# A change to a kernel

A Trainium2 kernel in Tile. Each change is traced through the code before it is run; then its result is given, and at the end why.

## The inputs

From the reference program:

~~~python
D_MODEL = 1024
BATCH = 1
SEQ = 512
DEPTH = 2
GRID_W = 64
CTX_LEN = 256
ROPE_THETA = 10000.0
NORM_EPS = 1e-6
NEG_INF = -1e30
BLOCK = 128
WINDOW = 128
A_HEADS = 8
A_KV_HEADS = 2
A_HEAD_DIM = 64
B_HEADS = 4
B_QK_DIM = 64
B_V_DIM = 2 * B_QK_DIM
A_Q_W = A_HEADS * A_HEAD_DIM
A_KV_W = A_KV_HEADS * A_HEAD_DIM
B_QK_W = B_HEADS * 2 * B_QK_DIM
B_V_W = B_HEADS * B_V_DIM
AB_Q_W = A_Q_W + B_QK_W
AB_IN_W = AB_Q_W + 2 * A_KV_W + B_QK_W + B_V_W
AB_OUT_W = A_Q_W + B_V_W
C_HEADS = 16
C_Q_LORA = 384
C_KV_LORA = 256
C_NOPE = 64
C_ROPE = 32
C_V = 64
C_IN_W = C_Q_LORA + C_KV_LORA + C_ROPE
C_OUT_W = C_HEADS * C_V
FFN_HIDDEN = ((8 * D_MODEL + 3 * 256 - 1) // (3 * 256)) * 256
N_EVEN = (DEPTH + 1) // 2
N_ODD = DEPTH // 2
F32 = jnp.float32
kernel_name = 'hybrid_dit_swa_diff_mla_prefix'
_drawn_inputs = setup_inputs
def setup_inputs(seed: int = 0) -> dict:
    key = jax.random.key(seed)
    ks = jax.random.split(key, 20)
    def nrm(k, shape, scale):
        return jax.random.normal(k, shape, F32) * scale
    d = D_MODEL
    return {
        'x': nrm(ks[0], (BATCH, SEQ, d), 1.0),
        'c': nrm(ks[1], (BATCH, d), 1.0),
        'ctx': nrm(ks[2], (BATCH, CTX_LEN, d), 1.0),
        'c_ctx': nrm(ks[3], (d,), 1.0),
        'ada_w': nrm(ks[4], (DEPTH, d, 6 * d), 0.5 * d ** -0.5),
        'ada_b': nrm(ks[5], (DEPTH, 6 * d), 0.01),
        'norm_g': 1.0 + nrm(ks[6], (DEPTH, 4, d), 0.05),
        'ffn_w13': nrm(ks[7], (DEPTH, d, 2 * FFN_HIDDEN), d ** -0.5),
        'ffn_w2': nrm(ks[8], (DEPTH, FFN_HIDDEN, d), FFN_HIDDEN ** -0.5),
        'ab_w_in': nrm(ks[9], (N_EVEN, d, AB_IN_W), d ** -0.5),
        'ab_w_out': nrm(ks[10], (N_EVEN, AB_OUT_W, d), AB_OUT_W ** -0.5),
        'ab_sink': nrm(ks[11], (N_EVEN, A_HEADS), 0.5),
        'diff_lambda': nrm(ks[12], (N_EVEN, 4, B_QK_DIM), 0.1),
        'diff_subln_g': 1.0 + nrm(ks[13], (N_EVEN, B_V_DIM), 0.05),
        'mla_w_in': nrm(ks[14], (N_ODD, d, C_IN_W), d ** -0.5),
        'mla_q_norm_g': 1.0 + nrm(ks[15], (N_ODD, C_Q_LORA), 0.05),
        'mla_kv_norm_g': 1.0 + nrm(ks[16], (N_ODD, C_KV_LORA), 0.05),
        'mla_wq_b': nrm(ks[17], (N_ODD, C_Q_LORA, C_HEADS * (C_NOPE + C_ROPE)), C_Q_LORA ** -0.5),
        'mla_wkv_b': nrm(ks[18], (N_ODD, C_KV_LORA, C_HEADS * (C_NOPE + C_V)), C_KV_LORA ** -0.5),
        'mla_w_out': nrm(ks[19], (N_ODD, C_OUT_W, d), C_OUT_W ** -0.5),
    }
def setup_inputs(seed=0):
    import zlib
    import numpy as np
    out = dict(_drawn_inputs(seed))
    spreads = {}
    factors = {'ab_sink': 55.296,
     'diff_lambda': 3.827,
     'diff_subln_g': 3.257,
     'mla_q_norm_g': 8.0,
     'mla_kv_norm_g': 3.924}
    for name, (base, spread) in spreads.items():
        noise = np.random.default_rng([zlib.crc32(name.encode()), seed]).standard_normal(out[name].shape)
        drawn = base * np.exp(spread * noise) if base else spread * noise
        out[name] = jnp.asarray(drawn.astype(out[name].dtype))
    for name, factor in factors.items():
        out[name] = (out[name] * factor).astype(out[name].dtype)
    return out
~~~

## The kernel

This version passes the check below. Parts that the changes do not touch are left out, as marked.

~~~python
from contextlib import ExitStack
import numpy as np
import concourse.bass as bass
import concourse.tile as tile
from concourse import mybir
F32 = mybir.dt.float32
F32R = mybir.dt.float32r
BF16 = mybir.dt.bfloat16
AF = mybir.ActivationFunctionType
ALU = mybir.AluOpType
AX = mybir.AxisListType
PSUM = bass.MemoryType.PSUM
DRAM = bass.MemoryType.DRAM
P = 128
D = 1024
NK = D // P
NX = 512
NC = 256
NT = NX + NC
HID = 2816
NF = HID // P
EPS = 1e-6
LAM0 = 0.2
MLA_SCALE = 96 ** -0.5
def pack_cols(inp):
    parts, at, off = [], {}, 0
# ... lines 27 to 29 left out
        at[name] = (off, a.shape[1])
# ... lines 31 to 41 left out
    return np.concatenate(parts, axis=1), at
def pack_weights(inp):
    parts, at, off = [], {}, 0
# ... lines 45 to 48 left out
        at[name] = (off, a.shape[1])
# ... lines 50 to 74 left out
    for i in range(8):
        put(f"qn{i}", wq[:, 2 * i:2 * i + 2, 0:64].reshape(384, 128))
        put(f"kn{i}", wkv[:, 2 * i:2 * i + 2, 0:64].reshape(256, 128))
    for i in range(4):
        put(f"qr{i}", wq[:, 4 * i:4 * i + 4, 64:96].reshape(384, 128))
        put(f"kv{i}", wkv[:, 4 * i:4 * i + 4, 64:128].reshape(256, 256))
    return np.concatenate(parts), at
# ... lines 82 to 88 stand in the diff
        j = d % ax
# ... lines 90 to 96 stand in the diff
    top = ExitStack()
    def pool(stack, name, bufs=1, side="left", **kw):
        return stack.enter_context(tc.tile_pool(name=name, bufs=bufs, side=side, reuse_waits="tile", **kw))
    def psum(stack, name, side="left"):
        return stack.enter_context(tc.tile_pool(name=name, bufs=1, side=side, space=PSUM, reuse_waits="tile"))
    def sub(out, a, hi):
        nc.vector.tensor_sub(out, a, hi.bitcast(F32))
    def scale_by(out, a, s):
        nc.gpsimd.tensor_scalar(out, a, s, 1.0, op0=ALU.mult, op1=ALU.mult)
    def move(out, in_):
        nc.sync.dma_start(out.bitcast(F32), in_.bitcast(F32))
    cst = pool(top, "cst")
    tiny = pool(top, "tiny", bufs=3)
    wst = pool(top, "wst")
    dram = top.enter_context(tc.tile_pool(name="dram", bufs=1, space=DRAM))
# ... lines 112 to 118 left out
    def col(name):
        a, n = cat[name]
        return cols[:, a:a + n]
# ... lines 122 to 153 left out
        def __init__(self, *parts):
            self.slots = [(pl, n) for pl, n in parts for _ in range(n)]
            self.at = {}
        def tile(self, shape, dt, tag, name):
            i = self.at[tag] = self.at.get(tag, -1) + 1
            pl, n = self.slots[i % len(self.slots)]
            return pl.tile(shape, dt, tag=tag, name=name, bufs=n)
    def load(src, width, ring=None):
        st = (ring or stage).tile([P, 1024], F32, tag="wst", name="wst")
# ... lines 163 to 166 left out
        h = wp.tile([P, width], F32R, tag="wh", name="wh")
# ... lines 168 to 172 left out
    def packed(name, ring=None):
        off, width = wat[name]
        return load(d["wpk"][off:off + P * width].rearrange("(p w) -> p w", p=P), width, ring)
    def unit(wp, name):
        return split(wp, packed(name))
# ... lines 178 to 184 left out
    def mm3(terms, outs, n):
        for _ in mm3_steps(terms, outs, n):
            pass
    def ada_round(l, r, bank, sbt, ring=None):
# ... lines 189 to 198 left out
        tp = bank()
# ... lines 200 to 202 left out
        dst = mods[l][:, 16 * r:16 * r + 16, :].rearrange("p (q b) s -> p q b s", q=4)
# ... lines 204 to 218 left out
        for _ in range(n):
            if next(gen, gen) is gen:
                break
    def gate_rows(l, i, s, ps, dst, tag="nt"):
# ... lines 223 to 229 left out
        nc.scalar.activation(junk, src, AF.Square, scale=float(width) ** -0.5, accum_out=ss)
# ... lines 231 to 241 left out
    def norm_mod(xt, xn, l, i, s, ps, tag, dst, done=None):
        r = rstd2(xt, "no")
        nc.scalar.mul(xn[:, 0:512], xt[:, 0:512], r)
        nc.vector.tensor_scalar(xn[:, 512:D], xt[:, 512:D], r, None, op0=ALU.mult)
        for j in range(2):
            tp = ps.tile([P, 512], F32, tag=tag, name="ntp")
            for b in range(4):
                nc.tensor.transpose(tp[:, P * b:P * b + P], xn[:, P * (4 * j + b):P * (4 * j + b) + P], ident)
            h = dst(j)
            a = amod[l][i][:, 4 * j:4 * j + 4, s].unsqueeze(2).to_broadcast([P, 4, P])
            b = mods[l][:, 24 * i + 4 * j:24 * i + 4 * j + 4, s].unsqueeze(2).to_broadcast([P, 4, P])
            nc.vector.tensor_mul(h, tp.rearrange("p (k t) -> p k t", k=4), a)
            nc.gpsimd.tensor_add(h, h, b)
            if done:
                done(j, h)
    def into(hT, c0):
        def done(j, h):
            oh = hT[0][:, 4 * j:4 * j + 4, c0:c0 + P]
            nc.scalar.copy(oh, h)
            sub(hT[1][:, 4 * j:4 * j + 4, c0:c0 + P], h, oh)
        return done
    def residual(y, xt, gg, t):
        r = rstd2(y, "re")
        for j, eng in enumerate((nc.gpsimd, nc.vector)):
            c = slice(512 * j, 512 * j + 512)
            nc.vector.scalar_tensor_tensor(t[:, c], y[:, c], r, gg(j), op0=ALU.mult, op1=ALU.mult)
            eng.tensor_add(xt[:, c], xt[:, c], t[:, c])
    xd = [[dram.tile([P, D], F32, tag=f"xd{i}_{t}", name=f"xd{i}_{t}") for t in range(6)] for i in range(3)]
    def x_in(t):
# ... lines 271 to 281 stand in the diff
            return hT[0][:, k, 0:NX], hT[1][:, k, 0:NX]
        def c(k):
            return hT[0][:, k, NX:NT], hT[1][:, k, NX:NT]
        return x, c
    def ktiles(hl, w=P):
        return lambda k: (hl[0][:, w * k:w * k + w], hl[1][:, w * k:w * k + w])
    def make_hT(pl, n=NT):
        return [pl.tile([P, NK, n], F32R, tag=f"hT{i}", name=f"hT{i}") for i in range(2)]
    class PS:
        def __init__(self, pl, bufs):
            self.pl, self.bufs = pl, bufs
        def tile(self, shape, dt, tag, name):
            return self.pl.tile(shape, dt, tag=tag, name=name, bufs=self.bufs[tag])
    s_l0 = ExitStack()
    qo = pool(s_l0, "qo")
    QO = qo.tile([P, 8, NT], F32, tag="QO", name="QO")
# ... lines 298 to 315 left out
    def shift_tile():
        return tb.tile([P, NX], F32, tag="ropesh", name="ropesh", bufs=1)
    def blocks(name, scale=None):
        st = packed(name)
        w = st.shape[1] // 2
        res = []
        for j in range(2):
            h, l = (wring.tile([P, 512], F32R, tag=x, name=x)[:, 0:w] for x in ("wh", "wl"))
# ... lines 324 to 335 left out
    with s_n:
# ... lines 337 to 339 left out
            xt = tn.tile([P, D], F32, tag="xt", name="xt", bufs=6)
# ... lines 341 to 345 left out
                st = ring_n.tile([P, 1024], F32, tag="wst", name="wst")
# ... lines 347 to 374 left out
        for t, xt in enumerate(xts):
            nc.scalar.mul(xt, xt, rstd(xt, D, junk, "st"))
            for j in range(2):
                tp = psn.tile([P, 512], F32, tag="nt", name="ntp")
# ... lines 379 to 382 left out
        first = [blocks("k0"), blocks("q0", 0.125)]
# ... lines 384 to 388 left out
    for nm, i in (("KS", 0), ("VA", 0), ("VB", 0), ("VB", 1), ("KS", 1), ("KS", 2), ("KS", 3), ("KS", 4)):
# ... lines 390 to 395 left out
    s_p2 = ExitStack()
    qsp = pool(s_p2, "qs")
    tabs = tb.tile([P, 2, NX], F32, tag="tabs", name="tabs")
    nc.sync.dma_start(tabs, d["tabs"][:, 0:2, :])
    def feat(w):
        big = bigs.tile([P, 1024], F32, tag="big", name="fps")
# ... lines 402 to 417 stand in the diff
            nc.scalar.copy(kb[64:128, c], src[64:128])
            sub(ka[64:128, c], src[0:64], ka[0:64, c])
# ... lines 420 to 426 stand in the diff
        idx = [(u, j) for u, c in enumerate(per) for j in range(c)]
        def mov(k):
            u, j = idx[k]
            return tuple(slabs[u][m][:, width * j:width * j + width] for m in range(2))
        return lambda ps: mm3(lambda k: (src[0][:, k, P * t:P * t + P], src[1][:, k, P * t:P * t + P]), [(ps, mov)], n)
    ada = ada_round(0, 1, lambda: ps1.tile([P, 512], F32, tag="nt", name="ada"), shift_tile, ring_x)
    steps(keys(0, first[0]), 99)
# ... lines 434 to 437 left out
    acc = [b[:, c:c + 384] for b in (bigs.tile([P, 1024], F32, tag="big", name="vps") for _ in range(2)) for c in (0, 512)]
    acc += [ps1.tile([P, 512], F32, tag="sm", name="vps")[:, 0:384] for _ in range(2)]
# ... lines 440 to 450 left out
        pa = acc[t][:, 0:128].rearrange("p (g d) -> p g d", g=2)
# ... lines 452 to 456 left out
        ps = ps1.tile([P, 512], F32, tag="sm", name="vps")
# ... lines 458 to 465 left out
    pa = pool(s_a, "p_a")
    ps2 = PS(psum(s_a, "ps_tp"), {"tp": 2})
    nlam = ctile([P, 1], "nlam")
    lamv = pa.tile([P, 4, 64], F32, tag="p", name="lamv", bufs=3)
    nc.sync.dma_start(lamv.rearrange("p a b -> p (a b)"), d["diff_lambda"].to_broadcast([P, 256]))
    lp = pa.tile([P, 2, 64], F32, tag="p", name="lp", bufs=3)
    nc.vector.tensor_mul(lp, lamv[:, 0:4:2, :], lamv[:, 1:4:2, :])
    le = small("le", 2)
    nc.vector.reduce_sum(le, lp, axis=AX.X)
    nc.scalar.activation(le, le, AF.Exp)
# ... lines 476 to 488 stand in the diff
        for n, (o, m) in enumerate(extra):
            nc.tensor.matmul(o, identb, m, start=False, stop=(n == len(extra) - 1))
    def exp_max(ps, p, total, tag="mx"):
        mx = small(tag)
        nc.vector.reduce_max(mx, ps, axis=AX.X, negate=True)
        nc.scalar.activation(p, ps, AF.Exp, bias=mx, accum_out=total)
    def softmax(ps, p):
        sm = small("sum")
# ... lines 497 to 501 left out
        tp = ps.tile([P, 512], F32, tag="tp", name="tp")
# ... lines 503 to 516 left out
    def head_a(h, q):
# ... lines 518 to 520 left out
        for sc in sct:
# ... lines 522 to 546 left out
                    tp = ps2.tile([P, 512], F32, tag="tp", name="tp")
# ... lines 548 to 564 left out
        t2 = soft(2)
# ... lines 566 to 570 left out
        pc = pa.tile([P, 644], F32, tag="p", name="pc", bufs=3)
# ... lines 572 to 578 left out
        pv = ps2.tile([P, 512], F32, tag="tp", name="pva")
# ... lines 580 to 591 left out
        tp = ps2.tile([P, 512], F32, tag="tp", name="tp")
# ... lines 593 to 597 left out
        pv = ps2.tile([P, 512], F32, tag="tp", name="pva")
        for c in range(2):
            for n in range(2):
                nc.tensor.matmul(pv[:, 0:NC], va[4 + c], hl[n][:, 256 * c:256 * c + 256],
                                 start=(c == 0 and n == 0), stop=(c == 1 and n == 1))
        fold(pv, NC, QO[r0:r0 + 64, h // 2, NX:NT], r0)
        yield
    def head_b(h, qs):
        s1 = tiny.tile([P, 8], F32, tag="s1", name="s1", bufs=2)
        def combine(p1, p2, t, s2):
# ... lines 608 to 615 stand in the diff
            k0 = NX if pr == 2 else 0
            pts = []
            for t in (2 * pr, 2 * pr + 1):
# ... lines 619 to 643 left out
        ms = ps2.tile([P, 512], F32, tag="tp", name="ms")
# ... lines 645 to 660 left out
    def rest():
        for i in range(4):
            yield from keys(1 + i)
            yield from queries(4 + i)
# ... lines 665 to 687 left out
    pb = pool(s_p2, "p_b", side="right")
# ... lines 689 to 692 left out
           for x in ada_round(l, r, lambda: ps2.tile([P, 512], F32, tag="tp", name="ada"),
                              lambda: pb.tile([P, 512], F32, tag="adasb", name="adasb", bufs=1)))
# ... lines 695 to 697 left out
        for _ in range(3):
# ... lines 699 to 703 left out
    for _ in prev:
# ... lines 705 to 715 left out
        b11, b21 = H[:, 0:4, P * t:P * t + P], H[:, 4:8, P * t:P * t + P]
        b12, b22 = H[:, 0:4, P * t + 256:P * t + 384], H[:, 4:8, P * t + 256:P * t + 384]
# ... lines 718 to 728 left out
        t2 = one(4, b22, t1, nc.vector)
        one(6, b21, t2, nc.vector)
    def out_proj(l, src, names, xsrc, xdst, T, order, stack, g0=None):
# ... lines 732 to 735 left out
            oh = to.tile([P, NK, P], F32R, tag="oh", name="oh")
# ... lines 737 to 752 left out
                ps = pso.tile([P, 512], F32, tag="sm", name="dps")
# ... lines 754 to 762 left out
        for t in order:
            s = int(t >= 4)
            xt = to.tile([P, D], F32, tag="xt", name="xt")
            nc.sync.dma_start(xt, xsrc(t))
            oh, ol = stationary(t) if ahead is None else ahead
            ahead = None
            y = pso.tile([P, 1024], F32, tag="big", name="y")
# ... lines 770 to 777 left out
            xn = to.tile([P, D], F32, tag="xn", name="xn")
            residual(y, xt, lambda j: gg[:, 512 * j:512 * j + 512], xn)
            nc.sync.dma_start(xdst(t), xt)
            if not s:
                norm_mod(xt, xn, l, 1, 0, pso, "nt", lambda j: src[:, 4 * j:4 * j + 4, P * t:P * t + P])
                if t < 2:
                    wino_first(src, T, t)
                else:
                    wino_rest(src, T, t - 2, to)
# ... lines 787 to 795 stand in the diff
            pl = self.tp if tag in ("yc", "S", "nh", "yx") else self.wp if tag in ("wh", "wl") else self.fp
            return pl.tile(shape, dt, tag=tag, name=tag, bufs=bufs)
        def block(self, src):
            h, l = (self.t([P, 512], x, self.nw, F32R)[:, 0:src.shape[1]] for x in ("wh", "wl"))
            nc.scalar.copy(h, src)
            sub(l, src, h)
            return h, l
        def down_blocks(self, p):
# ... lines 804 to 822 stand in the diff
                for n in range(2):
                    y = self.ps.tile([P, 512], F32, tag="y", name="y")
                    mm3(lambda k: tuple(acts[k][m][:, P * t:P * t + P] for m in range(2)),
                        [(y, lambda k: w2[k][n])], 2)
                    ya = yacc[:, t, 512 * n:512 * n + 512]
                    if p == 0:
                        nc.scalar.copy(ya, y)
                    else:
                        nc.vector.tensor_add(ya, y, ya)
                if p == NF // 2 - 1:
                    tail(t)
        def tail(self, s, yacc, xsrc, finish):
            gate = self.t([P, D], "S", 3)
            gg = [gate[:, 512 * j:512 * j + 512] for j in range(2)]
            gate_rows(self.l, 1, s, self.ps, lambda j: gg[j], "B")
            def one(t):
                if self.l and t > 1:
                    xt = load(xsrc(t), D)
                else:
                    xt = self.t([P, D], "S", 3)
                    nc.sync.dma_start(xt, xsrc(t))
# ... lines 844 to 852 stand in the diff
                    for j, (x, m) in enumerate(((w[0], 0), (w[0], 1), (w[1], 0))):
                        nc.tensor.matmul(ps, x, T[m][:, i, k, :], start=(start and k == 0 and j == 0),
                                         stop=(stop and k == 3 and j == 2), skip_group_check=True)
            def copy(ps):
                e = self.t([P, 256], "E", 6)
                nc.scalar.copy(e, ps)
                return e
            def matrix(nm, p, out):
                ua, ub = (packed(f"{nm}{self.l}_{f}") for f in (2 * p, 2 * p + 1))
                a11, a12 = ua[:, 0:512], ua[:, 512:1024]
                a21, a22 = ub[:, 0:512], ub[:, 512:1024]
                s13 = self.t([P, 1024], "S", 3)
                s24 = self.t([P, 1024], "S", 3)
                s1, s3, s2, s4 = s13[:, 0:512], s13[:, 512:1024], s24[:, 0:512], s24[:, 512:1024]
# ... lines 867 to 870 left out
                pa, pb, pc = (self.ps.tile([P, 512], F32, tag=x, name=x)[:, 0:256] for x in "ABC")
# ... lines 872 to 877 left out
                b22 = self.block(a22)
# ... lines 879 to 883 left out
                out(0, 1, pc, e2)
                product(pa, self.block(s3), 5, False)
                out(1, 1, pa, e5)
                def last():
                    product(pa, b22, 6, False)
                    out(1, 0, pa, None)
# ... lines 890 to 896 stand in the diff
                        nc.scalar.activation(o, ps, AF.Silu)
                    else:
                        nc.vector.tensor_add(o, ps, e)
                        nc.scalar.activation(o, o, AF.Silu)
                def up(i, n, ps, e, g=g):
                    o = g[i][:, 256 * n:256 * n + 256]
                    if e is None:
                        nc.vector.tensor_mul(o, ps, o)
                    else:
                        nc.vector.tensor_add(e, ps, e)
                        nc.gpsimd.tensor_mul(o, o, e)
# ... lines 908 to 926 stand in the diff
                for f in (2 * p, 2 * p + 1):
                    pss = []
                    for nm, tag in (("g", "A"), ("u", "C")):
                        u = packed(f"{nm}{self.l}_{f}")
                        w = [self.block(u[:, 512 * j:512 * j + 512]) for j in range(2)]
                        ps = self.ps.tile([P, 512], F32, tag=tag, name="cg")[:, 0:256]
                        mm3(lambda k: tuple(w[k // 4][m][:, P * (k % 4):P * (k % 4) + P] for m in range(2)),
                            [(ps, lambda k: (hc[0][:, k, :], hc[1][:, k, :]))], NK)
                        pss.append(ps)
                    a = self.t([P, 256], "g", 5)
                    nc.scalar.activation(a, pss[0], AF.Silu)
                    nc.vector.tensor_mul(a, pss[1], a)
# ... lines 939 to 951 stand in the diff
        return [pl.tile([P, NK, n], F32R, tag=f"{tag}{m}", name=f"h{m}") for m in range(2)]
    s_t = ExitStack()
    tpool = pool(s_t, "T", side="right")
    T = make_T(tpool, 7)
    s_o = ExitStack()
    out_proj(0, QO, d["ab_w_out"], x_in, lambda t: xd[0][t], T, (0, 1, 2, 3, 4, 5), s_o)
    s_o.close()
    s_l0.close()
    cpool = pool(s_t, "hc", side="right")
    s_f = ExitStack()
# ... lines 962 to 975 stand in the diff
        if not hx3:
            for m in range(2):
                h = tpool.tile([P, 7 * 1024], F32R, tag=f"T{m}", name=f"hx{m}")
# ... lines 979 to 1022 stand in the diff
                st = packed(f"mkv{i}")
                h, l = (w[:, 288 * a:288 * b] for w in wkv)
# ... lines 1025 to 1032 stand in the diff
                    st = packed(f"mq{k // 2}")
                w = fc.block(st[:, 384 * (k % 2):384 * (k % 2) + 384])
                for t in range(4):
                    for n, (a, b) in enumerate(((0, 0), (0, 1), (1, 0))):
# ... lines 1037 to 1117 stand in the diff
        r0 = 64 * e
        for pr in range(2):
            pts = []
            for i in (2 * pr, 2 * pr + 1):
# ... lines 1122 to 1128 stand in the diff
                scale_by(p, p, r)
                pts.append(p)
            pv = psb.tile([P, 512], F32, tag="pv", name="pvm")
            for j in range(0, 6, 2):
                hl = transposed([p[:, P * c:P * c + P] for c in (j, j + 1) for p in pts], psb, pt1)
                for c in range(2):
                    for n in range(2):
                        nc.tensor.matmul(pv[:, 0:256], V[:, j + c, h % 4].rearrange("p a b -> p (a b)"),
                                         hl[n][:, 256 * c:256 * c + 256],
                                         start=(j + c == 0 and n == 0), stop=(j + c == 5 and n == 1))
# ... lines 1139 to 1145 stand in the diff
        if p < 7:
            nxt = mla_proj(p + 1)
        for e in range(2):
# ... lines 1149 to 1153 left out
    s_t = ExitStack()
    tpool = pool(s_t, "T1")
    T = make_T(tpool, 8)
    g0 = tpool.tile([P, 2, NX], F32, tag="g0", name="g0")
    s_o = ExitStack()
    out_proj(1, OT, d["mla_w_out"], lambda t: xd[1][t], lambda t: xd[2][t], T, (0, 1, 2, 3), s_o, g0)
# ... lines 1160 to 1171 stand in the diff
def kernel(**inputs):
    import concourse.bacc as bacc
    from concourse.bass_utils import run_bass_kernel_spmd
    inp = {k: np.asarray(v) for k, v in inputs.items()}
# ... lines 1176 to 1190 left out
~~~

## The check

Each version is built for the chip and then run in the instruction-level simulator with its race detector on. The run must end, and the outputs must be finite and agree with the reference within bounds. A version can fail by a data race, a semaphore race, a deadlock, NaN or inf, wrong values, a read of memory that it has not written, or a refusal by the build. The simulator fills memory that was never written with NaN and refuses most reads of bytes that still belong to an earlier tile. Tile gives a tile its slot at its first write; tiles of one tag take their slots in the order in which the code first writes them, while other ready work may be reordered; a deadlock over slots is found when the kernel is built.

## Change 1, to the kernel above

~~~diff
--- before.py
+++ after.py
@@ -82,7 +82,7 @@
 def rope_tables():
     out = []
     t = np.arange(NX)
-    for rot, scale in ((64, 1.0), (32, 1.0), (32, MLA_SCALE)):
+    for rot in (64, 32):
         ax = rot // 2
         inv = (np.float32(10000.0) ** (-np.arange(0, ax, 2, dtype=np.float32) / np.float32(ax))).astype(np.float32)
         d = np.arange(P) % rot
@@ -90,7 +90,7 @@
         pos = np.where((d // ax)[:, None] == 0, (t // 64)[None], (t % 64)[None]).astype(np.float32)
         ang = (pos * inv[j % (ax // 2)][:, None]).astype(np.float32).astype(np.float64)
         sgn = np.where(j < ax // 2, -1.0, 1.0)[:, None]
-        out += [np.cos(ang) * scale, np.sin(ang) * sgn * scale]
+        out += [np.cos(ang), np.sin(ang) * sgn]
     return np.stack(out, axis=1).astype(np.float32)
 def build(tc, d, cat, wat):
     nc = tc.nc
@@ -271,11 +271,10 @@
         return d["x"][P * t:P * t + P, :] if t < 4 else d["ctx"][P * (t - 4):P * (t - 4) + P, :]
     def swap_mask(q):
         return [i ^ q for i in range(32)]
-    def rope(ps, dst, cos, sin, q, tmp, rows=P):
-        sh = tmp.tile([P, NX], F32, tag="ropesh", name="ropesh")[0:rows]
+    def rope(ps, dst, tab, q, sh):
         nc.vector.stream_shuffle(sh, ps, swap_mask(q))
-        nc.vector.tensor_mul(dst, ps, cos)
-        nc.gpsimd.tensor_mul(sh, sh, sin)
+        nc.vector.tensor_mul(dst, ps, tab[:, 0, :])
+        nc.gpsimd.tensor_mul(sh, sh, tab[:, 1, :])
         nc.vector.tensor_add(dst, dst, sh)
     def halves(hT):
         def x(k):
@@ -402,16 +401,10 @@
         x, c = halves(hT)
         yield from mm3_steps(in_blocks(w, P), [(big[:, 0:NX], x), (big[:, NX:NT], c)], NK)
         return big
-    def turn(ps, dst):
-        sh = shift_tile()
-        nc.vector.stream_shuffle(sh, ps[:, 0:NX], swap_mask(16))
-        nc.vector.tensor_mul(dst, ps[:, 0:NX], tabs[:, 0, :])
-        nc.gpsimd.tensor_mul(sh, sh, tabs[:, 1, :])
-        nc.vector.tensor_add(dst, dst, sh)
     def keys(i, w=None):
         big = yield from feat(w or blocks(f"k{i}"))
         r = tb.tile([P, NX], F32, tag="kr", name="kr")
-        turn(big, r)
+        rope(big[:, 0:NX], r, tabs, 16, shift_tile())
         ka, kb = KS[i][:, 0, :], KS[i][:, 1, :]
         for src, c in ((big[:, NX:NT], slice(NX, NT)), (r, slice(0, NX))):
             nc.scalar.copy(ka[0:64, c], src[0:64])
@@ -420,7 +413,7 @@
             sub(kb[0:64, c], src[64:128], kb[64:128, c])
     def queries(i, w=None):
         big = yield from feat(w or blocks(f"q{i}", 0.125))
-        turn(big, QO[:, i, 0:NX])
+        rope(big[:, 0:NX], QO[:, i, 0:NX], tabs, 16, shift_tile())
         nc.scalar.copy(QO[:, i, NX:NT], big[:, NX:NT])
     def tok(t, src, slabs, width, n=NK):
         per = [s[0].shape[1] // width for s in slabs]
@@ -476,13 +469,12 @@
     nc.vector.tensor_sub(nlam, le[:, 1:2], le[:, 0:1])
     nc.vector.tensor_scalar(nlam, nlam, -LAM0, None, op0=ALU.add)
     def stack(f, e, ring):
-        x, y = (ring.tile([P, NT], F32R, tag=n + "ab"[e], name=n + "ab"[e]) for n in "xy")
+        q = ring.tile([P, 2, NT], F32R, tag="q" + "ab"[e], name="q" + "ab"[e])
         a, b = slice(64 * e, 64 * e + 64), slice(64 - 64 * e, 128 - 64 * e)
-        nc.scalar.copy(x[a], QO[a, f, :])
-        nc.gpsimd.tensor_sub(y[a], QO[a, f, :], x[a].bitcast(F32))
-        move(x[b], x[a])
-        move(y[b], y[a])
-        return x, y
+        nc.scalar.copy(q[a, 0, :], QO[a, f, :])
+        nc.gpsimd.tensor_sub(q[a, 1, :], QO[a, f, :], q[a, 0, :].bitcast(F32))
+        move(q[b], q[a])
+        return q[:, 0, :], q[:, 1, :]
     def qk(out, q, ks, t, k0, k1, extra=()):
         nc.tensor.matmul(out, q[0][:, P * t:P * t + P], ks[:, k0:k1], start=True, stop=False)
         nc.tensor.matmul(out, q[1][:, P * t:P * t + P], ks[:, k0:k1], start=False, stop=not extra)
@@ -608,8 +600,11 @@
             c = small("cf")
             nc.vector.reciprocal(s2, s2)
             nc.gpsimd.tensor_scalar(c, s2, s1[:, t:t + 1], nlam, op0=ALU.mult, op1=ALU.mult)
-            scale_by(p2, p2, c)
-            nc.gpsimd.tensor_add(p1, p1, p2)
+            if t == 3:
+                nc.vector.scalar_tensor_tensor(p1, p2, c, p1, op0=ALU.mult, op1=ALU.add)
+            else:
+                scale_by(p2, p2, c)
+                nc.gpsimd.tensor_add(p1, p1, p2)
         o = QO[:, 4 + h, :]
         sq = pb.tile([P, NT], F32, tag="sq", name="sq", bufs=2)
         for pr in range(3):
@@ -787,9 +782,9 @@
         if g0 is not None:
             direct(1)
     class Ffn:
-        def __init__(self, l, stack, name, ps, nw=8, side="left"):
+        def __init__(self, l, stack, name, ps, nw=8, tail_pool=None):
             self.l, self.ps, self.nw = l, ps, nw
-            self.tp = pool(stack, name + "t", side=side)
+            self.tp = tail_pool or pool(stack, name + "t")
             self.wp = pool(stack, name + "w")
             self.fp = pool(stack, name)
         def t(self, shape, tag, bufs, dt=F32):
@@ -804,19 +799,75 @@
             res = []
             for f in (2 * p, 2 * p + 1):
                 st = load(d["ffn_w2"][self.l, P * f:P * f + P, :], D)
-                row = []
-                for n in range(2):
-                    h, l = self.t([P, 512], "w2h", 4, F32R), self.t([P, 512], "w2l", 4, F32R)
-                    nc.scalar.copy(h, st[:, 512 * n:512 * n + 512])
-                    sub(l, st[:, 512 * n:512 * n + 512], h)
-                    row.append((h, l))
-                res.append(row)
+                h, l = (self.t([P, 2, 512], x, 2, F32R) for x in ("w2h", "w2l"))
+                v = st.rearrange("p (n c) -> p n c", n=2)
+                nc.scalar.copy(h, v)
+                sub(l, v, h)
+                res.append([(h[:, n, :], l[:, n, :]) for n in range(2)])
             return res
+        def raw_rows(self, p, pl):
+            r = pl.tile([P, 2, 1024], F32, tag=f"hc{p % 2}", name="w2")
+            for i in range(2):
+                f = 2 * p + i
+                nc.sync.dma_start(r[:, i, :], d["ffn_w2"][self.l, P * f:P * f + P, :])
+            return r
         def act(self, a, n):
             h, l = self.t([P, n], "ah", 3, F32R), self.t([P, n], "al", 3, F32R)
             nc.scalar.copy(h, a)
             sub(l, a, h)
             return h, l
+        def down_group(self, gs, raw, yacc, first):
+            tmp = self.t([P, 1536], "dt", 1)
+            c0, c1 = slice(0, 256), slice(256, 512)
+            a11, a12, a21, a22 = gs[0][:, :, c0], gs[1][:, :, c0], gs[0][:, :, c1], gs[1][:, :, c1]
+            (b11, b12), (b21, b22) = ([r[:, :, 512 * n:512 * n + 512] for n in range(2)] for r in raw)
+            s3 = tmp[:, 1024:1536].rearrange("p (f t) -> p f t", f=2)
+            t2 = tmp[:, 0:1024].rearrange("p (f t) -> p f t", f=2)
+            def act(a):
+                h, l = (self.t([P, 512], x, 3, F32R).rearrange("p (f t) -> p f t", f=2) for x in ("ah", "al"))
+                nc.scalar.copy(h, a)
+                sub(l, a, h)
+                return h, l
+            def rows(b):
+                h, l = (self.t([P, 2, 512], x, 2, F32R) for x in ("w2h", "w2l"))
+                nc.scalar.copy(h, b)
+                sub(l, b, h)
+                return h, l
+            def product(ps, a, b, start, half, n, put=False):
+                for t in range(2):
+                    for f in range(2):
+                        for i, (x, y) in enumerate(((0, 0), (0, 1), (1, 0))):
+                            nc.tensor.matmul(ps[t], a[x][:, f, P * t:P * t + P], b[y][:, f, :],
+                                             start=(start and f == 0 and i == 0), stop=(f == 1 and i == 2),
+                                             skip_group_check=True)
+                for t in range(2):
+                    ya = yacc[:, 2 * half + t, 512 * n:512 * n + 512]
+                    if first and put:
+                        nc.scalar.copy(ya, ps[t])
+                    else:
+                        nc.vector.tensor_add(ya, ps[t], ya)
+            def banks():
+                return [self.ps.tile([P, 512], F32, tag="y", name="y") for _ in range(2)]
+            A11, B11 = act(a11), rows(b11)
+            nc.gpsimd.tensor_sub(s3, a11, a21)
+            nc.gpsimd.tensor_add(a21, a21, a22)
+            nc.gpsimd.tensor_sub(a11, a21, a11)
+            pa = banks()
+            product(pa, A11, B11, True, 0, 0, True)
+            nc.gpsimd.tensor_sub(b11, b12, b11)
+            nc.gpsimd.tensor_sub(t2, b22, b11)
+            pb = banks()
+            A12, B21 = act(a12), rows(b21)
+            product(pb, A12, B21, True, 0, 0)
+            product(pa, act(a11), rows(t2), False, 1, 0, True)
+            nc.gpsimd.tensor_sub(b12, b22, b12)
+            pc = banks()
+            product(pc, act(s3), rows(b12), True, 1, 1, True)
+            nc.gpsimd.tensor_sub(b21, b21, t2)
+            product(pa, act(a21), rows(b11), False, 1, 1)
+            nc.gpsimd.tensor_sub(a12, a12, a11)
+            product(pc, act(a22), rows(b21), False, 1, 0)
+            product(pa, act(a12), rows(b22), False, 0, 1, True)
         def down(self, p, acts, nt, yacc, tail):
             w2 = self.down_blocks(p)
             for t in range(nt):
@@ -844,9 +895,10 @@
                 residual(yacc[:, t, :], xt, lambda j: gg[j], yacc[:, t, :])
                 finish(t, xt, yacc[:, t, :])
             return one
-        def x_pass(self, T, xsrc, finish, between=None, g0=None):
+        def x_pass(self, T, xsrc, finish, rpool, between=None, g0=None):
             yacc = self.t([P, 4, D], "yx", 1)
             late = []
+            gs, raw = [], []
             def product(ps, a, i, start, stop=True):
                 for k in range(4):
                     w = [a[m][:, P * k:P * k + P] for m in range(2)]
@@ -890,7 +942,11 @@
                 late.append(last)
             for p in range(NF // 2):
                 first = p == 0 and g0 is not None
-                g = [g0[:, i, :] for i in range(2)] if first else [self.t([P, 512], "g", 5) for _ in range(2)]
+                gt = g0 if first else self.t([P, 2, 512], "g", 3)
+                g = [gt[:, i, :] for i in range(2)]
+                if p < NF // 2 - 1:
+                    gs.append(gt)
+                    raw.append(self.raw_rows(p, rpool))
                 def gate(i, n, ps, e, g=g):
                     o = g[i][:, 256 * n:256 * n + 256]
                     if e is None:
@@ -908,19 +964,17 @@
                 if not first:
                     matrix("g", p, gate)
                     matrix("u", p, up)
-                if between:
-                    between(p)
-                def rest(p=p, g=g):
-                    acts = [self.act(a, 512) for a in g]
-                    self.down(p, acts, 4, yacc, lambda t: self.x_tail(t))
                 if p == NF // 2 - 1:
                     while late:
                         late.pop()()
+                    if between:
+                        between()
                     self.x_tail = self.tail(0, yacc, xsrc, finish)
-                    rest()
-                else:
-                    late.insert(0, rest)
-        def c_pass(self, hc, xsrc, finish, after):
+                    acts = [self.act(a, 512) for a in g]
+                    self.down(p, acts, 4, yacc, lambda t: self.x_tail(t))
+                elif p % 2:
+                    late.insert(0, lambda p=p, gs=gs[-2:], raw=raw[-2:]: self.down_group(gs, raw, yacc, p == 1))
+        def c_pass(self, hc, after):
             yacc = self.t([P, 2, D], "yc", 1)
             for p in range(NF // 2):
                 acts = []
@@ -939,13 +993,11 @@
                     acts.append(self.act(a, 256))
                 self.down(p, acts, 2, yacc, lambda t: None)
                 after(p)
-            tail = self.tail(1, yacc, xsrc, finish)
-            for t in range(2):
-                tail(t)
+            return yacc
         def half(self, j):
             return self.t([P, 512], "nh", 2).rearrange("p (k t) -> p k t", k=4)
     def ffn_psum(stack, l):
-        return PS(psum(stack, f"ps_f{l}"), {"A": 2, "B": 1, "C": 2, "y": 3})
+        return PS(psum(stack, f"ps_f{l}"), {"A": 2, "B": 1, "C": 1, "y": 4})
     def make_T(pl, n):
         return [pl.tile([P, n, 4, 256], F32R, tag=f"T{m}", name=f"T{m}") for m in range(2)]
     def make_h(pl, tag, n):
@@ -962,14 +1014,14 @@
     s_fx = ExitStack()
     psf = ffn_psum(s_f, 0)
     ff = Ffn(0, s_fx, "fx0", psf)
-    hc = make_h(cpool, "hc", NC)
-    def ctx_norm(p):
-        if p == 4:
-            for t in (4, 5):
-                xt = ff.t([P, D], "S", 3)
-                nc.sync.dma_start(xt, xd[0][t])
-                xn = ff.t([P, D], "S", 3)
-                norm_mod(xt, xn, 0, 1, 1, ff.ps, "B", ff.half, into(hc, P * (t - 4)))
+    hc = []
+    def ctx_norm():
+        hc.extend(make_h(cpool, "hc", NC))
+        for t in (4, 5):
+            xt = ff.t([P, D], "S", 3)
+            nc.sync.dma_start(xt, xd[0][t])
+            xn = ff.t([P, D], "S", 3)
+            norm_mod(xt, xn, 0, 1, 1, ff.ps, "B", ff.half, into(hc, P * (t - 4)))
     hx3, wkv = [], []
     def finish_x0(t, xt, xn):
         nc.sync.dma_start(xd[1][t], xt)
@@ -979,44 +1031,51 @@
                 hx3.append(h[:, 0:4096].rearrange("p (k t) -> p k t", k=NK))
                 wkv.append(h[:, 4096:4096 + 288 * NK])
         norm_mod(xt, xn, 1, 0, 0, ff.ps, "B", ff.half, into(hx3, P * t))
-    ff.x_pass(T, lambda t: xd[0][t], finish_x0, ctx_norm)
+    ff.x_pass(T, lambda t: xd[0][t], finish_x0, cpool, ctx_norm)
     s_fx.close()
     s_m = ExitStack()
     lat = pool(s_m, "lat")
     kvT = [lat.tile([P, 2, NT], F32R, tag=f"kvT{i}", name=f"kvT{i}") for i in range(2)]
     qT = [lat.tile([P, 3, NX], F32R, tag=f"qT{i}", name=f"qT{i}") for i in range(2)]
-    KR = [lat.tile([32, NT], F32R, tag=f"KR{i}", name=f"KR{i}") for i in range(2)]
+    KR = lat.tile([32, 2, NT], F32R, tag="KR", name="KR")
     krT = lat.tile([32, NT], F32, tag="krT", name="krT")
+    tabm = lat.tile([P, 2, NX], F32, tag="tabm", name="tabm")
+    nc.sync.dma_start(tabm, d["tabs"][:, 2:4, :])
     s_fc = ExitStack()
-    fc = Ffn(0, s_fc, "fc0", psf, nw=7, side="right")
+    fc = Ffn(0, s_fc, "fc0", psf, nw=5, tail_pool=pool(s_f, "fct", side="right"))
     hc3 = []
     def finish_c0(t, xt, xn):
         if not hc3:
             hc3.extend(make_h(cpool, "hc", NC))
         norm_mod(xt, xn, 1, 0, 1, psf, "B", fc.half, into(hc3, P * t))
-    def lat_T(t, ps, g, dst, n, extra, tmp, pst, tag):
+    def lat_T(t, ps, g, dst, n, extra, tmp, tag):
         w = P * n + extra
-        xn = tmp.tile([P, 512], F32, tag="ln", name="ln", bufs=2)
+        xn = tmp()
         r = rstd(ps[:, 0:P * n], P * n, xn[:, 0:P * n], "la")
         nc.vector.tensor_scalar(xn[:, 0:P * n], ps[:, 0:P * n], r, None, op0=ALU.mult)
         if extra:
             nc.scalar.copy(xn[:, P * n:w], ps[:, P * n:w])
-        tp = pst.tile([P, 512], F32, tag=tag, name="ltp")
+        tp = psf.tile([P, 512], F32, tag=tag, name="ltp")
         for b in range(n):
             nc.tensor.transpose(tp[:, P * b:P * b + P], xn[:, P * b:P * b + P], ident)
         if extra:
             nc.tensor.transpose(tp[0:extra, P * n:P * n + P], xn[:, P * n:w], ident)
             nc.scalar.copy(krT[:, P * t:P * t + P], tp[0:extra, P * n:P * n + P])
-        h = tmp.tile([P, 512], F32, tag="ln", name="lh", bufs=2)[:, 0:P * n].rearrange("p (k t) -> p k t", k=n)
+        h = tmp()[:, 0:P * n].rearrange("p (k t) -> p k t", k=n)
         nc.vector.tensor_mul(h, tp[:, 0:P * n].rearrange("p (k t) -> p k t", k=n),
                              g.unsqueeze(2).to_broadcast([P, n, P]))
         oh = dst[0][:, :, P * t:P * t + P]
         nc.scalar.copy(oh, h)
         sub(dst[1][:, :, P * t:P * t + P], h, oh)
-    def kv_lat(t, tmp, pst, tags):
-        ps = pst.tile([P, 512], F32, tag=tags[0], name="kvps")
+    def kv_lat(t, tmp, tags):
+        ps = psf.tile([P, 512], F32, tag=tags[0], name="kvps")
         tok(t % 4, hx3 if t < 4 else hc3, [wkv], 288)(ps[:, 0:288])
-        lat_T(t, ps, col("kvg"), kvT, 2, 32, tmp, pst, tags[1])
+        lat_T(t, ps, col("kvg"), kvT, 2, 32, tmp, tags[1])
+    def key_rope(c):
+        nc.scalar.copy(KR[:, 0, c], krT[:, c])
+        sub(KR[:, 1, c], krT[:, c], KR[:, 0, c])
+    def scratch():
+        return lat.tile([P, 512], F32, tag="ln", name="ln", bufs=2)
     def kv_lat_x(p):
         if p == 5:
             for i, (a, b) in enumerate(((0, 3), (3, 6), (6, 8))):
@@ -1025,8 +1084,11 @@
                 nc.scalar.copy(h, st)
                 sub(l, st, h)
         if 6 <= p < 10:
-            kv_lat(p - 6, fc.fp, psf, "AC")
+            kv_lat(p - 6, scratch, "AC")
         if p == 10:
+            k = krT[:, 0:NX]
+            rope(k, k, tabm[0:32], 8, scratch()[0:32])
+            key_rope(slice(0, NX))
             pss = [psf.tile([P, 512], F32, tag=tag, name="qps") for tag in "AACC"]
             for k in range(NK):
                 if k % 2 == 0:
@@ -1037,81 +1099,95 @@
                         nc.tensor.matmul(pss[t][:, 0:384], hx3[a][:, k, P * t:P * t + P], w[b],
                                          start=(k == 0 and n == 0), stop=(k == NK - 1 and n == 2))
             for t in range(4):
-                lat_T(t, pss[t], col("qg"), qT, 3, 0, fc.fp, psf, "y")
-    fc.c_pass(hc, lambda t: xd[0][4 + t], finish_c0, kv_lat_x)
+                lat_T(t, pss[t], col("qg"), qT, 3, 0, scratch, "y")
+    yc = fc.c_pass(hc, kv_lat_x)
     s_fc.close()
+    s_l1 = ExitStack()
+    s_ma = ExitStack()
+    kqp = pool(s_ma, "kq", bufs=2)
+    w1p = pool(s_ma, "w_n1", bufs=1)
+    kv_x = lambda k: tuple(kvT[m][:, k, 0:NX] for m in range(2))
+    kv_c = lambda k: tuple(kvT[m][:, k, NX:NT] for m in range(2))
+    q_x = lambda k: tuple(qT[m][:, k, :] for m in range(2))
+    def mla_rope(g, wp, ps):
+        mm3(ktiles(unit(wp, f"qr{g}")), [(ps, q_x)], 3)
+        rq = scratch()
+        rope(ps, rq, tabm, 8, scratch())
+        RQ = kqp.tile([P, 2, NX], F32R, tag="RQ", name="RQ")
+        scaled(RQ[:, 0, :], RQ[:, 1, :], rq)
+        return RQ
+    def scaled(hi, lo, a):
+        nc.scalar.mul(hi, a, MLA_SCALE)
+        nc.vector.scalar_tensor_tensor(lo, a, MLA_SCALE, hi.bitcast(F32), op0=ALU.mult, op1=ALU.subtract)
+    def mla_queries(p, wp, ps, RQ):
+        mm3(ktiles(unit(wp, f"qn{p}")), [(ps, q_x)], 3)
+        Q = kqp.tile([P, 2, 2, NX], F32R, tag="Q", name="Q")
+        scaled(Q[:, 0, 0, :], Q[:, 1, 0, :], ps)
+        move(Q[0:64, :, 1, :], Q[64:128, :, 0, :])
+        for e in range(2):
+            r = 64 * (p % 2) + 32 * e
+            move(Q[64:96, :, e, :], RQ[r:r + 32])
+        return Q
+    def mla_keys(p, wp, ps, parts, K=None):
+        mm3(ktiles(unit(wp, f"kn{p}")), parts, 2)
+        c = slice(NX if parts[0][1] is kv_c else 0, NX if parts[-1][1] is kv_x else NT)
+        if K is None:
+            K = kqp.tile([P, 2, 2, NT], F32R, tag="K", name="K")
+        nc.scalar.copy(K[:, 0, 0, c], ps)
+        sub(K[:, 1, 0, c], ps, K[:, 0, 0, c])
+        move(K[0:64, :, 1, c], K[64:128, :, 0, c])
+        for e in range(2):
+            move(K[64:96, :, e, c], KR[:, :, c])
+        return K
+    def early(tag):
+        return psf.tile([P, 512], F32, tag=tag, name="early")
+    KQ = []
+    for p in range(2):
+        ps = early("C")
+        KQ.append([mla_keys(p, w1p, ps, [(ps, kv_x)])])
+    RQ = mla_rope(0, w1p, early("C"))
+    for p in range(2):
+        KQ[p].append(mla_queries(p, w1p, early("C"), RQ))
+    tail = fc.tail(1, yc, lambda t: xd[0][4 + t], finish_c0)
+    for t in range(2):
+        tail(t)
+    for t in (4, 5):
+        kv_lat(t, lambda: fc.t([P, 512], "nh", 2), "Ay")
+    key_rope(slice(NX, NT))
+    for p in range(2):
+        ps = early("A")[:, 0:NC]
+        mla_keys(p, w1p, ps, [(ps, kv_c)], KQ[p][0])
     s_f.close()
-    s_l1 = ExitStack()
-    s_mi = ExitStack()
-    tm = pool(s_mi, "t_m", bufs=3)
-    psm = PS(psum(s_mi, "ps_m"), {"sm": 4, "nt": 4})
-    for t in (4, 5):
-        kv_lat(t, tm, psm, ("sm", "nt"))
-    krr = tm.tile([32, NT], F32, tag="krr", name="krr", bufs=1)
-    tabk = tm.tile([32, 2, NX], F32, tag="tabk", name="tabk", bufs=1)
-    nc.sync.dma_start(tabk, d["tabs"][0:32, 2:4, :])
-    rope(krT[:, 0:NX], krr[:, 0:NX], tabk[:, 0, :], tabk[:, 1, :], 8, tm, rows=32)
-    nc.vector.tensor_copy(krr[:, NX:NT], krT[:, NX:NT])
-    nc.scalar.copy(KR[0], krr)
-    sub(KR[1], krr, KR[0])
-    s_mi.close()
     s_t.close()
-    tabp = pool(s_m, "tabm")
-    tabm = tabp.tile([P, 2, NX], F32, tag="tabm", name="tabm")
-    nc.sync.dma_start(tabm, d["tabs"][:, 4:6, :])
     o1 = pool(s_l1, "o1", side="right")
     OT = o1.tile([P, 8, NX], F32, tag="OT", name="OT")
-    s_ma = ExitStack()
-    wp = pool(s_ma, "w_n", bufs=4, side="right")
-    kqp = pool(s_ma, "kq", bufs=2, side="right")
+    wp = pool(s_ma, "w_n", bufs=3, side="right")
     vp = pool(s_ma, "v1", bufs=2, side="right")
     pp1 = pool(s_ma, "pp1", bufs=6, side="right")
     pt1 = pool(s_ma, "pt1", bufs=3, side="right")
-    tq = pool(s_ma, "tq", bufs=2, side="right")
     psb = PS(psum(s_ma, "ps_n"), {"sc": 2, "pv": 1, "tp": 2, "ada": 1})
-    kv_x = lambda k: tuple(kvT[m][:, k, 0:NX] for m in range(2))
-    kv_c = lambda k: tuple(kvT[m][:, k, NX:NT] for m in range(2))
-    q_x = lambda k: tuple(qT[m][:, k, :] for m in range(2))
+    def mla_values(g):
+        w = unit(wp, f"kv{g}")
+        V = vp.tile([P, 6, 4, 2, 64], F32R, tag="V", name="V")
+        for t in range(6):
+            ps = psb.tile([P, 512], F32, tag="tp", name="vps")
+            mm3(lambda k: tuple(kvT[m][:, k, P * t:P * t + P] for m in range(2)),
+                [(ps[:, 0:256], ktiles(w, 256))], 2)
+            v = ps[:, 0:256].rearrange("p (h d) -> p h d", h=4)
+            nc.scalar.copy(V[:, t, :, 0, :], v)
+            sub(V[:, t, :, 1, :], v, V[:, t, :, 0, :])
+        return V
     def mla_proj(p):
-        g = p // 2
         if p % 2 == 0:
-            w = unit(wp, f"kv{g}")
-            V = vp.tile([P, 6, 4, 2, 64], F32R, tag="V", name="V")
-            for t in range(6):
-                ps = psb.tile([P, 512], F32, tag="tp", name="vps")
-                mm3(lambda k: tuple(kvT[m][:, k, P * t:P * t + P] for m in range(2)),
-                    [(ps[:, 0:256], ktiles(w, 256))], 2)
-                v = ps[:, 0:256].rearrange("p (h d) -> p h d", h=4)
-                nc.scalar.copy(V[:, t, :, 0, :], v)
-                sub(V[:, t, :, 1, :], v, V[:, t, :, 0, :])
-            w = unit(wp, f"qr{g}")
-            ps = psb.tile([P, 512], F32, tag="tp", name="qrps")
-            mm3(ktiles(w), [(ps, q_x)], 3)
-            rq = tq.tile([P, NX], F32, tag="rq", name="rq")
-            rope(ps, rq, tabm[:, 0, :], tabm[:, 1, :], 8, tq)
-            RQ = [kqp.tile([P, NX], F32R, tag=f"RQ{m}", name="RQ") for m in range(2)]
-            nc.scalar.copy(RQ[0], rq)
-            sub(RQ[1], rq, RQ[0])
-            state["V"], state["RQ"] = V, RQ
-        w = unit(wp, f"kn{p}")
-        big = psb.tile([P, 1024], F32, tag="sc", name="knps")
-        mm3(ktiles(w), [(big[:, 0:NX], kv_x), (big[:, NX:NT], kv_c)], 2)
-        K = [kqp.tile([P, 2, NT], F32R, tag=f"K{m}", name="K") for m in range(2)]
-        nc.scalar.copy(K[0][:, 0, :], big[:, 0:NT])
-        sub(K[1][:, 0, :], big[:, 0:NT], K[0][:, 0, :])
-        w = unit(wp, f"qn{p}")
-        ps = psb.tile([P, 512], F32, tag="tp", name="qnps")
-        mm3(ktiles(w), [(ps, q_x)], 3)
-        Q = [kqp.tile([P, 2, NX], F32R, tag=f"Q{m}", name="Q") for m in range(2)]
-        nc.scalar.mul(Q[0][:, 0, :], ps, MLA_SCALE)
-        nc.vector.scalar_tensor_tensor(Q[1][:, 0, :], ps, MLA_SCALE, Q[0][:, 0, :].bitcast(F32),
-                                       op0=ALU.mult, op1=ALU.subtract)
-        for m in range(2):
-            for a, rope_rows in ((K[m], lambda e: KR[m]),
-                                 (Q[m], lambda e: state["RQ"][m][64 * (p % 2) + 32 * e:64 * (p % 2) + 32 * e + 32])):
-                move(a[0:64, 1, :], a[64:128, 0, :])
-                for e in range(2):
-                    move(a[64:96, e, :], rope_rows(e))
+            state["V"] = mla_values(p // 2)
+            if p:
+                state["RQ"] = mla_rope(p // 2, wp, psb.tile([P, 512], F32, tag="tp", name="qrps"))
+        if p < 2:
+            K, Q = KQ[p]
+        else:
+            big = psb.tile([P, 1024], F32, tag="sc", name="knps")
+            K = mla_keys(p, wp, big[:, 0:NT], [(big[:, 0:NX], kv_x), (big[:, NX:NT], kv_c)])
+            Q = mla_queries(p, wp, psb.tile([P, 512], F32, tag="tp", name="qnps"), state["RQ"])
         return K, Q, state["V"]
     def mla_head(h, K, Q, V):
         e = h % 2
@@ -1122,7 +1198,7 @@
                 ps = psb.tile([P, 1024], F32, tag="sc", name="scm")
                 for n, (a, b) in enumerate(((0, 0), (0, 1), (1, 0))):
                     for k0, k1 in ((0, NX), (NX, NT)):
-                        nc.tensor.matmul(ps[:, k0:k1], Q[a][0:96, e, P * i:P * i + P], K[b][0:96, e, k0:k1],
+                        nc.tensor.matmul(ps[:, k0:k1], Q[0:96, a, e, P * i:P * i + P], K[0:96, b, e, k0:k1],
                                          start=(n == 0), stop=(n == 2))
                 p = pp1.tile([P, 768], F32, tag="p", name="p")
                 r = softmax(ps[:, 0:NT], p)
@@ -1139,7 +1215,7 @@
             fold(pv, 256, OT[r0:r0 + 64, h // 2, 256 * pr:256 * pr + 256], r0)
     state = {}
     ada = (x for r in (2,) for x in ada_round(1, r, lambda: psb.tile([P, 512], F32, tag="ada", name="ada"),
-                                                lambda: tq.tile([P, 512], F32, tag="ropesh", name="adasb")))
+                                                lambda: scratch()))
     nxt = mla_proj(0)
     for p in range(8):
         cur = nxt
@@ -1160,12 +1236,12 @@
     s_o.close()
     s_l1.close()
     s_f = ExitStack()
-    ff = Ffn(1, s_f, "fx1", ffn_psum(s_f, 1))
+    ff = Ffn(1, s_f, "fx1", ffn_psum(s_f, 1), nw=6)
     def finish_x1(t, xt, xn):
         for j in range(2):
             c = slice(512 * j, 512 * j + 512)
             nc.sync.dma_start(d["out"][P * t:P * t + P, c], xt[:, c])
-    ff.x_pass(T, lambda t: xd[2][t], finish_x1, g0=g0)
+    ff.x_pass(T, lambda t: xd[2][t], finish_x1, pool(s_f, "w2_1"), g0=g0)
     s_f.close()
     s_t.close()
     top.close()
~~~

### Trace

1. Hunks, in the diff's order.
- `rope_tables`: six tables become four (64 and 32, unscaled).
- `rope`, `turn`, `keys`, `queries`: one `rope(ps, dst, tab, q, sh)`.
- `stack`: the x/y tiles become one `q[P,2,NT]`.
- `combine`: at `t == 3` a VectorE `scalar_tensor_tensor`.
- `Ffn.__init__`: `tail_pool` replaces `side`.
- `down_blocks` makes [P,2,512] tiles; `raw_rows` and `down_group` are new (tags `hc0`/`hc1`, `dt`, `ah`/`al`, `w2h`/`w2l`, PSUM `y`).
- `x_pass`: `rpool`, paired groups, `between()` once; `g` has 3 buffers of [P,2,512].
- `c_pass` returns `yacc`.
- `ffn_psum`: C goes 2 to 1, y goes 3 to 4.
- `ctx_norm` makes `hc` late.
- MLA setup: `KR` [32,2,NT], `tabm` in `lat`, `fc` with `nw=5`, `lat_T`/`kv_lat` through `psf`, key rope at p == 10.
- K/Q building is split, pairs 0 and 1 early in PSUM C and A.
- `mla_head` indexing, `ada` scratch, and layer 1's `nw=6` and `w2_1` pool.

2. Tables and rope. `tabs` reads columns 0:2 (rot 64), `tabm` reads 2:4 (rot 32). The MLA scale formerly in tables 4:6 now sits in `scaled`: hi = a·s, lo = a·s − hi. `rope(k, k, tabm[0:32], 8, ...)` works in place: the shuffle reads `k` into `sh` first, then `dst = ps*cos` covers identical addresses, then `sh` is added. Tile tracks those dependencies. Values agree.

3. `stack` and `combine`. `move(q[b], q[a])` copies both halves after both writers, and the returned slices keep the old meaning. The `t == 3` form computes p2·c + p1, with `c` a [P,1] scalar, the same sum. No fault there.

4. `down_group` algebra. s3 = a11−a21, S1 = a21+a22 (in a21), S2 = S1−a11 (in a11); T1 = b12−b11 (in b11), T2 = b22−T1, T3 = b22−b12 (in b12), and `b21` becomes b21−T2. Row half is `half`, column half is `n`. pa holds P1 = A11·B11, put into (0,0). pb holds A12·B21, added into (0,0). pa then gains S2·T2, put into (1,0). pc = S3·T3, put into (1,1). pa plus S1·T1 is added into (1,1). pc plus a22·(b21−T2) is added into (1,0). pa plus (a12−S2)·b22 is put into (0,1).
Check (1,0) = P1 + S2·T2 + S3·T3 + a22(b21−T2): Winograd's form with that sign, consistent. (1,1) = U2 + S3T3 + S1T1, and (0,1) = U2 + S1T1 + S4·b22, where pa includes S1T1 by then. Both agree.
Each first write per half-column is a put, with adds afterwards. At (0,0) the order is copy, then add.

5. `down_group` slots. `banks()` takes two `y` tiles at a time: pa (2), pb (2), pc (2), six for four slots. pb's last reader is its `tensor_add`, before pc's first matmul in code order, so pc takes pb's banks while pa stays. That closes. PSUM sums to 2+1+1+4 = 8 banks.

6. `raw_rows` lifetime. At p=2 the DMA wants `hc0`, held by `raw[0]` until p=1's group has run. That group needs only `g` tiles 0 and 1 and raws 0 and 1, all written, so nothing circular appears; the third `g` buffer serves p=2. Bytes: 2·1024·4 = 8192, equal to `make_h`'s 8·256·4 for tags `hc0`/`hc1`. At p = 10 `between()` follows the drained `late`, so `hc` can take those slots.

7. Users of tag C, now a single bank. `matrix` takes one tile each of A, B and C. `c_pass` takes A and C once per f, released by the Silu and the multiply. `kv_lat(p - 6, scratch, "AC")` takes one A and one C. These fit.
The remaining user is in `kv_lat_x` at p == 10:
`pss = [psf.tile([P, 512], F32, tag=tag, name="qps") for tag in "AACC"]`.
This line is unchanged and asks for two A and two C tiles. `psf = ffn_psum(s_f, 0)` now gives A 2 and C 1. Question: can `pss[3]` share the bank after `pss[2]`?

8. That loop, by hand. For k = 0, t = 0 and 1 write `pss[0]` and `pss[1]` in the two A banks, and t = 2 writes `pss[2]`, taking the sole C slot. For t = 3 the matmul with `start=(k == 0 and n == 0)` is `pss[3]`'s first write, needing the same slot. It frees only after `pss[2]`'s last access: `stop=(k == NK - 1 and n == 2)` at k = 7, then the readers in `lat_T(2, pss[2], ...)`, which follow the loop.

9. Could reordering rescue it, with the scheduler running `pss[2]`'s k = 1..7 first while `pss[3]` is held? Each k has its own `w = fc.block(st[...])`, a `wh` and a `wl` tile with `bufs=self.nw`, and `fc` now has `nw=5`. The w tile of k = 0 is read by t = 3's matmuls, which wait for C, so it is not released; the same holds for k = 1, 2, 3 and 4. At k = 5 the sixth `wh` finds all five slots held. `pss[2]` therefore never reaches k = 7. The circle: `pss[3]` k=0 needs C, C needs `pss[2]` at k=7, that needs w of k=7, that needs a `wh` slot, that needs `pss[3]` k=0. Any order meets it. In the version before, C had two slots, so `pss[3]` had its own bank and each w was released within its own k.

10. Remaining places. `mla_keys` in two parts writes columns 0:NX, then NX:NT, before `mla_head` reads rows 0:96. `RQ` from group 0 serves p = 0 and 1. `early("C")` tiles are read once each in sequence. `KR` is written for x at p == 10 and for ctx before the second part. No earlier failure appears here. The unseen lines of `matrix` and `load` do not bear on step 9.

11. Weighing. The circle in step 9 follows from printed counts (C = 1, two C tiles interleaved across eight k, five w buffers) and holds on every schedule. A slot deadlock is found when the kernel is built, so it should precede any simulated value. The forecast is a deadlock at the query-latent projection.

Verdict before the run: it deadlocks (chance of passing: 3 in 100).

### Result

The version deadlocked.

~~~text
DeadlockException: Deadlock detected!
Tile wh_11686 (needed by I-11688, InstTensorCopy from kernel.py::795) is waiting for a slot of tag 'wh' (without tag= or offset=, a tile's tag is its name) of pool 'fc0w' (bufs=5); all of that tag's slots are held by wh_11602, wh_11618, wh_11636, wh_11652, wh_11670.
Tile wst_11843 (needed by I-11844, InstDMACopy from kernel.py::163) is waiting for a slot of tag 'wst' (without tag= or offset=, a tile's tag is its name) of pool 'wst' (bufs=3); all of that tag's slots are held by wst_11668, wst_11702, wst_11824.
Tile wh_11826 (needed by I-11828, InstTensorCopy from kernel.py::169) is waiting for a slot of tag 'wh' (without tag= or offset=, a tile's tag is its name) of pool 'w_n1' (bufs=1); all of that tag's slots are held by wh_11807.
Tile qps_11599 (needed by I-11615, InstMatmult from kernel.py::1099) is waiting for a slot of tag 'C' of pool 'ps_f0' (bufs=1); all of that tag's slots are held by qps_11598.
Tile kvps_12006 (needed by I-12007, InstMatmult from kernel.py::183) is waiting for a slot of tag 'A' of pool 'ps_f0' (bufs=2); all of that tag's slots are held by qps_11596, qps_11597.
If the tiles on a line above must be live at the same time, raise bufs= for their tag or give some of them another tag.
  line 1263, in kernel: with tile.TileContext(nc, schedule_with_timeline_sim=True) as tc:
~~~

## Trying a fix

Steps 7 to 9 found it: qps_11599 is `pss[3]`, held off C's single bank by qps_11598, `pss[2]`, and wh_11686 is the sixth block against `fc0w`'s five. The repair supplies a fourth free bank: B, unused by `c_pass`, keeps the PSUM total and C's reduction.

~~~diff
--- before.py
+++ after.py
@@ -1090,5 +1090,5 @@
             rope(k, k, tabm[0:32], 8, scratch()[0:32])
             key_rope(slice(0, NX))
-            pss = [psf.tile([P, 512], F32, tag=tag, name="qps") for tag in "AACC"]
+            pss = [psf.tile([P, 512], F32, tag=tag, name="qps") for tag in "AABC"]
             for k in range(NK):
                 if k % 2 == 0:
~~~

A 2, B 1 and C 1 give the four accumulators four banks, so each k releases its `wh`; `lat_T` transposes through `y`. B's later users, the gate rows and `norm_mod` of the context tail, follow `lat_T`. PSUM stays at eight banks. The risk is a second fault hidden behind this one: `scratch()` shared by rope and `ada`, or layer 1 with `nw=6`, both resting partly on left-out lines. A pass is likelier. Chance of passing: 79 in 100.

The patched version passed the check.

The pass confirms that a fourth free bank ends the cycle, and that neither the shared `scratch()` nor `nw=6` hid a failure under this check; the patched version was not run on a chip. It cures the fault and keeps C at one bank. What it gives up is B during the query projection: the tail's B tiles wait for `pss[2]`'s readers. No other printed line had to change for the check to pass.

## Why change 1 failed

A tile waits while all slots of its tag are held, a rule that the message itself prints. Accumulator tiles of one tag that stay open together across a loop therefore need one slot each, or the operand ring must hold the blocks of the whole loop. The `pss` line stood unchanged in the passing kernel, where `"C": 2` gave `pss[3]` its own bank.

On a chip. The build stops while the instructions are being ordered, so no program exists and nothing reaches a chip.

The trace in hindsight. Steps 8 and 9 decided it, and they hold. Two side statements are false. Step 7, "The remaining user is in `kv_lat_x` at p == 10": `early("C")` also takes C, five times (two keys, one rope, two queries), which step 10 itself mentions. Step 10, "`early("C")` tiles are read once each in sequence": each is read twice, for example by `nc.scalar.copy(K[:, 0, 0, c], ps)` and the following `sub`. Neither touches the finding. The algebra of step 4 and the slot counts of steps 5 and 6 recount correctly, and the patched version, which keeps those lines, passed the check. Step 7's use of `matrix` rests partly on left-out lines.

To carry over. When a change cuts the buffers of a tag, list every block that keeps several tiles of that tag open across a loop, and count the ring buffers their shared operands hold meanwhile.
